# A change to a kernel

A Trainium2 kernel in Tile. Each change is traced through the code before it is run; then its result is given, and at the end why.

## The inputs

From the reference program:

~~~python
D_MODEL = 2048
BATCH = 1
SEQ = 256
DEPTH = 1
DEC_BATCH = 1
DEC_SEQ = 1024
PAST_LEN = 128
N_MEM = 256
D_MIX = D_MODEL
EPS = 1e-6
SSD_WIDTH = D_MIX // 2
SSD_HEAD_DIM = 64
SSD_HEADS = SSD_WIDTH // SSD_HEAD_DIM
SSD_GROUPS = 2
SSD_STATE = 128
SSD_CHUNK = 128
D_CONV = 5
CONV_CH = SSD_WIDTH + 2 * SSD_GROUPS * SSD_STATE
DT_MIN = 1e-3
DT_MAX = 1e-1
ATT_WIDTH = D_MIX // 4
ATT_HEAD_DIM = 64
ATT_HEADS = ATT_WIDTH // ATT_HEAD_DIM
ATT_KV_HEADS = 2
WINDOW = 128
BLOCK = 128
MEM_WIDTH = D_MIX - SSD_WIDTH - ATT_WIDTH
MEM_HEADS = 4
MEM_HEAD_DIM = MEM_WIDTH // MEM_HEADS
IN_SIZES = (CONV_CH, SSD_WIDTH, 2 * SSD_HEADS,
            ATT_HEADS * ATT_HEAD_DIM, ATT_KV_HEADS * ATT_HEAD_DIM, ATT_KV_HEADS * ATT_HEAD_DIM, ATT_WIDTH,
            MEM_WIDTH, MEM_WIDTH)
D_IN = sum(IN_SIZES)
kernel_name = 'hymba_bidir_ssd_swa_mem_encoder'
_drawn_inputs = setup_inputs
def setup_inputs(seed: int = 0) -> dict:
    key = jax.random.key(seed)
    ks = jax.random.split(key, 24)
    f32 = jnp.float32
    def nrm(k, shape, scale):
        return jax.random.normal(k, shape, f32) * scale
    u = jax.random.uniform(ks[8], (DEPTH, 2, SSD_HEADS), f32)
    dt0 = jnp.exp(u * (math.log(DT_MAX) - math.log(DT_MIN)) + math.log(DT_MIN))
    return {
        'x_prompt': nrm(ks[0], (BATCH, SEQ, D_MODEL), 1.0),
        'x_sample': nrm(ks[1], (DEC_BATCH, DEC_SEQ, D_MODEL), 1.0),
        'mem_prompt': nrm(ks[2], (BATCH, N_MEM, D_MODEL), 1.0),
        'mem_sample': nrm(ks[3], (DEC_BATCH, N_MEM, D_MODEL), 1.0),
        'norm_g': 1.0 + nrm(ks[4], (DEPTH, D_MODEL), 0.02),
        'w_in': nrm(ks[5], (DEPTH, D_MODEL, D_IN), D_MODEL ** -0.5),
        'conv_w': nrm(ks[6], (DEPTH, D_CONV, CONV_CH), D_CONV ** -0.5),
        'conv_b': nrm(ks[7], (DEPTH, CONV_CH), 0.02),
        'dt_bias': dt0 + jnp.log(-jnp.expm1(-dt0)),
        'a_log': jnp.log(jax.random.uniform(ks[9], (DEPTH, 2, SSD_HEADS), f32, minval=1.0, maxval=16.0)),
        'd_skip': 1.0 + nrm(ks[10], (DEPTH, SSD_HEADS), 0.02),
        'ssd_norm_g': 1.0 + nrm(ks[11], (DEPTH, SSD_WIDTH), 0.02),
        'q_norm_g': 1.0 + nrm(ks[12], (DEPTH, ATT_HEAD_DIM), 0.02),
        'k_norm_g': 1.0 + nrm(ks[13], (DEPTH, ATT_HEAD_DIM), 0.02),
        'sink': nrm(ks[14], (DEPTH, ATT_HEADS), 0.5),
        'mem_norm_g': 1.0 + nrm(ks[15], (DEPTH, D_MODEL), 0.02),
        'w_mem_kv': nrm(ks[16], (DEPTH, D_MODEL, 2 * MEM_WIDTH), D_MODEL ** -0.5),
        'mq_norm_g': 1.0 + nrm(ks[17], (DEPTH, MEM_HEAD_DIM), 0.02),
        'mk_norm_g': 1.0 + nrm(ks[18], (DEPTH, MEM_HEAD_DIM), 0.02),
        'w_out': nrm(ks[19], (DEPTH, D_MIX, D_MODEL), D_MIX ** -0.5),
    }
def setup_inputs(seed=0):
    import zlib
    import numpy as np
    out = dict(_drawn_inputs(seed))
    spreads = {}
    factors = {'norm_g': 3.399,
     'conv_b': 2.924,
     'd_skip': 8.0,
     'ssd_norm_g': 4.785,
     'q_norm_g': 8.0,
     'k_norm_g': 8.0,
     'sink': 8.0,
     'mem_norm_g': 8.0,
     'mq_norm_g': 8.0,
     'mk_norm_g': 8.0}
    for name, (base, spread) in spreads.items():
        noise = np.random.default_rng([zlib.crc32(name.encode()), seed]).standard_normal(out[name].shape)
        drawn = base * np.exp(spread * noise) if base else spread * noise
        out[name] = __import__('jax').numpy.asarray(drawn.astype(out[name].dtype))
    for name, factor in factors.items():
        out[name] = (out[name] * factor).astype(out[name].dtype)
    return out
~~~

## The kernel

This version passes the check below. Parts that the changes do not touch are left out, as marked.

~~~python
import math
from collections import deque
from contextlib import ExitStack
import concourse.bass as bass
import concourse.tile as tile
from concourse import mybir
from concourse.masks import make_identity
from concourse._compat import with_exitstack
F32 = mybir.dt.float32
F32R = mybir.dt.float32r
BF16 = mybir.dt.bfloat16
I32 = mybir.dt.int32
# ... lines 13 to 15 left out
AX = mybir.AxisListType
P = 128
D = 2048
KT = D // P
NT = 10
NS = 8
EPS = 1e-6
HP = (30, 100, 100)
MR = ((1.75, 0), (1.75, 0))
# ... lines 25 to 32 stand in the diff
@with_exitstack
def hymba_encoder_kernel(
    ctx: ExitStack,
    tc: tile.TileContext,
    x_prompt, x_sample, mem_prompt, mem_sample, dt_bias, a_log, d_skip, q_norm_g, k_norm_g, sink,
    mq_norm_g, mk_norm_g, x_turned, mem_turned, w_in_laid, w_in_pairs, w_mem_laid, w_out_laid, w_out_pairs, vecs,
    y_first, y_turned,
):
    nc = tc.nc
    V, A, G, T, S = nc.vector, nc.scalar, nc.gpsimd, nc.tensor, nc.sync
# ... lines 43 to 48 left out
    xp = ctx.enter_context(tc.tile_pool(name="xp", bufs=1))
    wp = ctx.enter_context(tc.tile_pool(name="wp", bufs=3))
    rp = ctx.enter_context(tc.tile_pool(name="rp", bufs=2))
    ev = ctx.enter_context(tc.tile_pool(name="ev", bufs=2))
    sm = ctx.enter_context(tc.tile_pool(name="sm", bufs=2))
# ... lines 54 to 60 left out
    def lconst(shape, name, dtype=F32):
        return cl.tile(shape, dtype, tag=name, name=name)
# ... lines 63 to 77 left out
    def dram(shape, name):
        return dr.tile(shape, F32, tag=name, name=name)
    xbc_d = dram([12, P, NT * P], "xbc_d")
    z_d = [[dram([P, 512], f"z{c}_{t}") for t in range(NT)] for c in range(2)]
    zT_d = [[dram([P, 4, 640], f"zT{c}_{g}") for g in range(2)] for c in range(2)]
# ... lines 83 to 90 stand in the diff
    mk_d = dram([P, 4, 256], "mk_d")
    ac_d = [dram([160, P], f"ac_{g}") for g in range(2)]
    mr_d = [dram([P, 512], f"mr_{i}") for i in range(4)]
    mv_d = dram([P, 4, 512], "mv_d")
    def rsqrt(dst, src, scale, n):
        G.tensor_scalar(out=dst, in0=src, scalar1=scale, scalar2=EPS, op0=ALU.mult, op1=ALU.add)
        G.tensor_tensor(out=dst, in0=dst, in1=mhalf[:, :n], op=ALU.pow)
    def hv(ap, n=8):
        return ap.rearrange("p (h d) -> p h d", h=n)
    def hb(ap, n, d):
        return ap.unsqueeze(2).broadcast_to([P, n, d])
# ... lines 102 to 104 left out
    def queue(lane, fn, ts):
        for t in ts:
            lanes[lane].append(((fn.__name__, t), fn(t)))
    marks = []
    def step(lane):
        name, gen = lane[0]
        try:
            with ExitStack() as st:
                for ins in marks:
                    st.enter_context(tc.issue_after(ins))
                next(gen)
        except StopIteration:
            lane.popleft()
            done.add(name)
    owed = [0.0, 0.0]
    def pump(rates):
        for i in range(2):
            owed[i] = owed[i] + rates[i] if lanes[i] else 0.0
        while max(owed) >= 1:
# ... lines 124 to 132 left out
    cur = {}
    pend, loaded = deque(), deque()
    last_load = [None]
    def new_quad(q):
        cur["H", q] = xp.tile([P, 4, 640], F32R, tag=f"xH{q}", name=f"xH{q}")
        cur["L", q] = xp.tile([P, 4, 640], F32R, tag=f"xL{q}", name=f"xL{q}")
    def fill_direct(q, j, src, gain=None, n=640, norm=False):
# ... lines 140 to 171 left out
    def w_out_rows(c):
        return w_laid(w_out_laid[c], 512)
    TURNED = [4 * q + m for q in (0, 2, 1, 3) for m in range(4)]
    PAIRED = [k + 8 * i for k in range(8) for i in range(2)]
    def block_tok(w, nt, evac, before_last=None, feats=range(KT), places=range(KT)):
        load, n = w
        last = len(feats) - 1
        ps = [acc.tile([P, 512], F32, tag="acc", name="acc") for _ in range(nt)]
        hls = {}
        for k in range(last + 1):
            raw = wp.tile([P, 512], F32, tag="wraw", name="wraw", bufs=RB)
            load(feats[k], raw[:, :n])
            with tc.high_priority(offset=HP[2]):
                h = wp.tile([P, 512], F32R, tag="wh", name="wh", bufs=WB)
                l = wp.tile([P, 512], F32R, tag="wl", name="wl", bufs=WB)
                wsplit(raw[:, :n], h[:, :n], l[:, :n])
            hls[k] = h, l
            if k == last - 1:
                continue
            if k == last and before_last is not None:
                before_last(k)
            for t in range(nt):
                for k_ in ((k - 1, k) if k == last else (k,)):
                    q, m = divmod(places[k_], 4)
                    h, l = hls[k_]
                    sh = cur["H", q][:, m, t * P:(t + 1) * P]
                    sl = cur["L", q][:, m, t * P:(t + 1) * P]
                    T.matmul(ps[t][:, :n], sh, h[:, :n], start=(k_ == 0), stop=False)
                    T.matmul(ps[t][:, :n], sh, l[:, :n], start=False, stop=False)
                    T.matmul(ps[t][:, :n], sl, h[:, :n], start=False, stop=(k_ == last))
                if k == last:
                    with tc.high_priority(offset=HP[0]):
                        evac(t, ps[t])
            if k == last:
                yield k - 1
            yield k
    def block_feat(name, evac):
        ps = [[acc.tile([P, 512], F32, tag="acc", name="acc") for _ in range(2)] for _ in range(2)]
# ... lines 210 to 240 left out
    def ev_gate(c, base):
        def f(i, ps):
            z = ev.tile([P, 512], F32, tag="evt" if i % 2 else "evu", name="zs")
            A.activation(z, ps, AF.Tanh, scale=0.5)
            V.scalar_tensor_tensor(out=z, in0=z, scalar=1.0, in1=ps, op0=ALU.add, op1=ALU.mult)
            S.dma_start(z_d[c][base + i], z)
        return f
    def ev_gateT(c, grp, f0):
        def f(fc, ps):
            z = ev.tile([P, 640], F32, tag="evu", name="zs")
            for b in range(2):
                zb, p = z[:, b * 320:b * 320 + 320], ps[b][:, :320]
                A.activation(zb, p, AF.Tanh, scale=0.5)
                V.scalar_tensor_tensor(out=zb, in0=zb, scalar=1.0, in1=p, op0=ALU.add, op1=ALU.mult)
            S.dma_start(zT_d[c][grp][:, f0 + fc, :], z)
        return f
    def ev_raw(dst, base):
        def f(i, ps):
            z = ev.tile([P, 512], F32, tag="evt" if i % 2 else "evu", name="qs")
            A.activation(z, ps, AF.Copy)
            S.dma_start(dst[base + i], z)
        return f
    def ev_dtkv(base):
        def f(i, ps):
            r = ev.tile([P, 288], F32, tag="evt" if i % 2 else "evu", name="kvraw")
            A.activation(r, ps[:, :288], AF.Copy)
            S.dma_start(kv_d[base + i], r)
        return f
    left = deque()
    def some_left():
        with ExitStack() as st:
            for ins in marks:
                st.enter_context(tc.issue_after(ins))
            left.popleft()()
    def conv_work(grp, fc, u):
# ... lines 276 to 278 left out
        def first_tap():
            c.append(ev.tile([P, 650], F32, tag="evt", name="c")[:, :n])
            A.activation(c[0], u[:, :n], AF.Identity, scale=cw[0], bias=vec[:, R_CB + fc:R_CB + fc + 1])
        def tap(k):
            if grp == 0 and k == 2:
                V.tensor_copy(carry[:, fc, :], u[:, 638:642])
            V.scalar_tensor_tensor(out=c[0], in0=u[:, k:k + n], scalar=cw[k], in1=c[0], op0=ALU.mult, op1=ALU.add)
        def silu():
            A.activation(u[:, :n], c[0], AF.Tanh)
        def last():
            V.scalar_tensor_tensor(out=u[:, :n], in0=u[:, :n], scalar=1.0, in1=c[0], op0=ALU.add, op1=ALU.mult)
# ... lines 290 to 302 left out
    def ev_conv(grp, f0):
        us = []
        def f(fc, ps):
            fc = f0 + fc
            u = ev.tile([P, 650], F32, tag="evu", name="u")
            V.tensor_copy(u[:, 0:4], carry[:, fc, :])
            V.memset(u[:, 388:392], 0.0)
            V.memset(u[:, 648:650], 0.0)
            A.activation(u[:, 4:324], ps[0][:, :320], AF.Copy)
            A.activation(u[:, 324:388], ps[1][:, :64], AF.Copy)
            A.activation(u[:, 392:648], ps[1][:, 64:320], AF.Copy)
            us.append(u)
# ... lines 315 to 321 stand in the diff
                yt = rp.tile([P, 640], F32, tag="ch", name="yt", bufs=CH)[:, :512]
            else:
# ... lines 324 to 330 stand in the diff
    def ev_mk(i, ps):
        kr = ev.tile([P, 512], F32, tag="evt" if i % 2 else "evu", name="mkr")
        A.activation(kr, ps, AF.Copy)
        S.dma_start(mr_d[i], kr)
    def ev_mv(i, ps):
        o = ev.tile([P, 512], F32, tag="evt" if i % 2 else "evu", name="mvo")
        A.activation(o, ps, AF.Copy)
        S.dma_start(mv_d[:, i, :], o)
    def mk_prep(i):
        kr = w2("mkr")
# ... lines 341 to 343 left out
        ss = sm.tile([P, 4], F32, tag="s4", name="ss", bufs=4)
        sq = w2("sq")
        rm = rx[:, 10 + i:11 + i]
        A.activation(sq, kr, AF.Square, scale=rm)
        V.reduce_sum(out=ss, in_=hv(sq, 4), axis=AX.X)
        r = sm.tile([P, 4], F32, tag="s4", name="r", bufs=4)
# ... lines 350 to 352 left out
        V.scalar_tensor_tensor(out=hv(kr, 4), in0=hv(kr, 4), scalar=rm, in1=hb(r, 4, P), op0=ALU.mult, op1=ALU.mult)
        V.tensor_mul(hv(kr, 4), hv(kr, 4), gm.unsqueeze(1).broadcast_to([P, 4, P]))
        yield
        yield
        ps = psum("pmk")
# ... lines 358 to 360 left out
        if i < 2:
            A.activation(mkH[:, :, c], hv(ps, 4), AF.Copy)
            V.tensor_sub(mkL[:, :, c], hv(ps, 4), mkH[:, :, c].bitcast(F32))
        else:
            o = w2("mko")
            A.activation(o, ps, AF.Copy)
            S.dma_start(mk_d[:, :, c], hv(o, 4))
        yield
    def mem_values(b):
        S.dma_start(mv, mv_d[:, 2 * b:2 * b + 2, :])
        yield
        yield
        for a in range(2):
            V.tensor_scalar(out=mv[:, a, :], in0=mv[:, a, :], scalar1=rx[:, 10 + 2 * b + a:11 + 2 * b + a],
# ... lines 375 to 383 stand in the diff
        yield
    def k_prep(t):
        r = w2("kr")[:, :P]
        S.dma_start(r, kv_d[t][:, 32:160])
        yield
        ss = sm.tile([P, 2], F32, tag="s2", name="kss", bufs=4)
        sq = w2("ksq")[:, :P]
        A.activation(sq, r, AF.Square)
        V.reduce_sum(out=ss, in_=hv(sq, 2), axis=AX.X)
        rr = sm.tile([P, 2], F32, tag="s2", name="krr", bufs=4)
        rsqrt(rr, ss, 1.0 / 64, 2)
# ... lines 395 to 397 left out
        V.tensor_mul(r3, r3, hb(rr, 2, 64))
        V.tensor_mul(r3, r3, gq.unsqueeze(1).broadcast_to([P, 2, 64]))
        kh = mp.tile([P, 4, 2, 64], F32R, tag="wa", name="kh", bufs=WA)
        for d in range(2):
            A.activation(kh[:, 0:2, d, :], r3, AF.Copy)
# ... lines 403 to 406 left out
        ps = psum("pk")
# ... lines 408 to 413 left out
        A.activation(kL[:, :, c], hv(ps[:, 256:], 2), AF.Copy)
# ... lines 415 to 423 left out
    def dt_prep(t0):
        grp = t0 // 5
# ... lines 426 to 436 left out
        e, s = [mp.tile([P, 512], F32, tag="xs", name=n, bufs=2)[:, :160] for n in "es"]
        w, l = [mp.tile([P, 512], F32, tag="ya", name=n, bufs=2)[:, :160] for n in "wl"]
        V.scalar_tensor_tensor(out=e, in0=x, scalar=-1.0, in1=x, op0=ALU.mult, op1=ALU.min)
        A.activation(e, e, AF.Exp)
        V.tensor_scalar(out=s, in0=e, scalar1=2.0, scalar2=None, op0=ALU.add)
        V.reciprocal(out=s, in_=s)
        V.tensor_mul(s, s, e)
        V.tensor_mul(w, s, s)
        V.tensor_scalar(out=e, in0=w, scalar1=1.0 / 17, scalar2=None, op0=ALU.mult)
        for c in (15, 13, 11, 9, 7, 5, 3):
            V.scalar_tensor_tensor(out=e, in0=e, scalar=1.0 / c, in1=w, op0=ALU.add, op1=ALU.mult)
        V.scalar_tensor_tensor(out=e, in0=e, scalar=1.0, in1=s, op0=ALU.add, op1=ALU.mult)
        V.tensor_scalar(out=e, in0=e, scalar1=2.0, scalar2=None, op0=ALU.mult)
        V.scalar_tensor_tensor(out=x, in0=x, scalar=0.0, in1=e, op0=ALU.max, op1=ALU.add)
# ... lines 451 to 454 left out
        V.tensor_scalar(out=w, in0=x, scalar1=1e-30, scalar2=None, op0=ALU.max)
        V.tensor_scalar(out=l, in0=w.bitcast(I32), scalar1=math.log(2.0) / 2 ** 23, scalar2=-126.957 * math.log(2.0),
                        op0=ALU.mult, op1=ALU.add)
# ... lines 458 to 460 left out
        G.affine_select(out=lower, in_=ones, compare_op=ALU.is_ge, fill=0.0, base=0,
                        pattern=[[-1, P]], channel_multiplier=1)
        yield
        ps = psum("pacs")
# ... lines 465 to 470 left out
        for _ in range(2):
# ... lines 472 to 477 left out
            V.scalar_tensor_tensor(out=l, in0=d, scalar=2.0, in1=l, op0=ALU.mult, op1=ALU.add)
        A.activation(flat(eacs_all), ac[:, 0:160], AF.Exp)
        A.activation(flat(cd_all), ac[:, 160:320], AF.Exp)
        V.tensor_sub(wj, l, ac[:, 0:160])
        V.tensor_add(dd, wj, ac[:, 160:320])
        A.activation(dd, dd, AF.Exp)
        yield
        ps = psum("pact")
# ... lines 486 to 488 left out
        A.activation(acT[:, :P], ps[:, :P], AF.Copy)
        A.activation(acT[:32, P:2 * P], ps[:32, P:2 * P], AF.Copy)
# ... lines 491 to 493 left out
    def attn(t):
# ... lines 495 to 497 left out
        nk = na * P
        d0 = (k0 - (t - 1)) * P
        s0 = k0 if t < 4 else k0 - 3
        grp, ti = divmod(t, 5)
        tc_ = slice(ti * P, (ti + 1) * P)
        q = w2("q")
        S.dma_start(q, q_d[t])
        yield
        sq = w2("sq")
        A.activation(sq, q, AF.Square)
        ss = sm.tile([P, 8], F32, tag="s8", name="qss", bufs=4)
# ... lines 509 to 514 stand in the diff
        V.tensor_mul(q3, q3, hb(r, 8, 64))
        yield
        qT = []
        for b in range(2):
            qh = mp.tile([P, 4, 2, 64], F32R, tag="wa", name="qh", bufs=WA)
            qb = q3[:, 4 * b:4 * b + 4, :]
            A.activation(qh[:, :, 0, :], qb, AF.Copy)
# ... lines 522 to 526 left out
                T.transpose(ps[:, a * P:(a + 1) * P].bitcast(F32R), qf[:, a * P:(a + 1) * P], identr)
            o = mp.tile([P, 512], F32R, tag="qT", name="qT", bufs=2)
            A.activation(o, ps, AF.Copy)
            qT.append(o)
# ... lines 531 to 562 stand in the diff
                                op0=ALU.mult, op1=ALU.mult)
            state_[rr] = lg
        def turn_(rr):
            lg = state_.pop(rr)
            if rr % 2 == 0:
                state_["pT"] = mp.tile([P, 2, 2, 384], F32, tag="pT", name="pT", bufs=1)
            pT = state_["pT"]
            for kv in range(2):
                pt = psum("ppt")
                for a in range(na):
                    T.transpose(pt[:, a * P:(a + 1) * P], lg[:, kv, a * P:(a + 1) * P], ident)
                A.activation(pT[:, kv, rr % 2, :nk], pt[:, :nk], AF.Copy)
        oT = w2("oT")
        def values(half):
            pT = state_.pop("pT")
            po = psum("po")
            for a in range(na):
                for kv in range(2):
                    T.matmul(hv(po[kv * 64:kv * 64 + 64, :2 * P], 2), v_all[:, s0 + a, kv * 64:kv * 64 + 64],
                             pT[:, kv, :, a * P:(a + 1) * P], start=(a == 0), stop=(a == na - 1))
# ... lines 583 to 607 left out
    def mem_attn(t):
        grp, ti = divmod(t, 5)
# ... lines 610 to 617 left out
        V.reduce_sum(out=ss, in_=hv(sq, 4), axis=AX.X)
# ... lines 619 to 621 left out
        ps = psum("pmq")
# ... lines 623 to 633 left out
        def scores(hp):
# ... lines 635 to 642 left out
            m = sm.tile([P, 2], F32, tag="m2", name="mm", bufs=10)
            V.reduce_max(out=m, in_=hv(ps, 2), axis=AX.X)
            V.scalar_tensor_tensor(out=m, in0=m, scalar=-1.0, in1=r[:, 2 * hp:2 * hp + 2], op0=ALU.mult, op1=ALU.mult)
            pr = mp.tile([P, 512], F32, tag="lg", name="mpr", bufs=2)
            den = sm.tile([P, 2], F32, tag="m2", name="mden", bufs=10)
            for j in range(2):
                A.activation(pr[:, j * 256:(j + 1) * 256], ps[:, j * 256:(j + 1) * 256], AF.Exp,
                             scale=r[:, 2 * hp + j:2 * hp + j + 1], bias=m[:, j:j + 1], accum_out=den[:, j:j + 1])
# ... lines 651 to 691 left out
    def wb(name, dtype=F32, shape=(P, 512)):
        return mp.tile(list(shape), dtype, tag="wb", name=name, bufs=WBB)
    def ssd_up(t):
        first = t in (0, NS)
        last = t in (NS - 1, NT - 1)
        tok = slice(t * P, (t + 1) * P)
# ... lines 698 to 705 left out
        for _ in range(6 if t == 0 else 8 if t == 4 else 3):
            yield
        ps = psum("pcb")
# ... lines 709 to 711 left out
        bth = mp.tile([P, 2, P], F32R, tag="btok", name="bth", bufs=1)
        btl = mp.tile([P, 2, P], F32R, tag="btl", name="btl", bufs=1)
        V.tensor_copy(bth, hv(ps[:, 256:512], 2))
        V.tensor_sub(btl, hv(ps[:, 256:512], 2), bth.bitcast(F32))
        cb = mp.tile([P, 2, P], F32, tag="cb", name="cb", bufs=1)
        A.activation(cb, hv(ps[:, :256], 2), AF.Copy)
        yield
        cd2 = wb("cd2", shape=(P, 2, P))
        V.tensor_mul(cd2, cb, ident.unsqueeze(1).broadcast_to([P, 2, P]))
        cbd = sm.tile([P, 2], F32, tag="s2", name="cbd", bufs=4)
        V.reduce_sum(out=cbd, in_=cd2, axis=AX.X)
        dco = sm.tile([P, 16], F32, tag="dco", name="dco", bufs=2)
        for g in range(2):
            c = slice(8 * g, 8 * g + 8)
            V.scalar_tensor_tensor(out=dco[:, c], in0=dt_all[:, t, 16 + 8 * g:24 + 8 * g], scalar=cbd[:, g:g + 1],
                                   in1=dskip[:, c], op0=ALU.mult, op1=ALU.add)
        mts = {}
        rows_ = {}
        def rows(q):
            rf = mp.tile([P, 512], F32, tag="rf", name="rf", bufs=2)
            mt = mp.tile([P, 512], F32, tag="rb", name="rb", bufs=RBB)
            r0 = 32 * (t % 5) + 4 * q
            for d, r in enumerate((rf, mt)):
# ... lines 735 to 737 left out
        xsT = []
        for g in range(2):
            ps = psum("pxs")
# ... lines 741 to 747 stand in the diff
            T.matmul(ps, bth[:, g, :], h, start=True, stop=False)
            T.matmul(ps, bth[:, g, :], l, start=False, stop=False)
            T.matmul(ps, btl[:, g, :], h, start=False, stop=True)
        ya = []
        for g in range(2):
            c = slice(g * 512, (g + 1) * 512)
            a = mp.tile([P, 512], F32, tag="ya", name="ya", bufs=2)
            ya.append(a)
            rows(g)
            if not last:
# ... lines 758 to 760 left out
                A.activation(fh, xf, AF.Copy)
# ... lines 762 to 769 left out
            if not first:
# ... lines 771 to 773 left out
                A.activation(bh, xb, AF.Copy)
# ... lines 775 to 808 left out
        def diag(g):
# ... lines 810 to 814 left out
            sk = wb("sk") if not first else ya[g]
# ... lines 816 to 871 left out
    def ssd_down(t):
        first = t in (0, NS)
        last = t in (NS - 1, NT - 1)
        tok = slice(t * P, (t + 1) * P)
# ... lines 876 to 884 left out
            z = mp.tile([P, 512], F32, tag="xs", name="zd", bufs=2)
# ... lines 886 to 916 left out
        G.tensor_scalar(out=rs, in0=rs, scalar1=0.5, scalar2=None, op0=ALU.mult)
# ... lines 918 to 937 left out
        A.activation(b, b, AF.Copy, scale=vec[:, R_SG + k:R_SG + k + 1])
# ... lines 939 to 951 left out
            rows[k] = [xp.tile([P, 8, 320], F32R, tag=f"x{n}{k - 4}", name=f"r{n}") for n in "HL"]
# ... lines 953 to 964 left out
    def beside_step(j):
        with ExitStack() as st:
            for ins in marks:
                st.enter_context(tc.issue_after(ins))
            for f, *args in sorted(plan.get(j, ()), key=lambda x: (x[0] is seven_load, x[1])):
                f(*args)
    def ev_pair(u):
# ... lines 972 to 976 left out
        def add(out, ps, x):
            V.tensor_tensor(out=out, in0=ps, in1=x, op=ALU.add)
        def f(p, ps):
            if p == 1:
                A.activation(w[:, 0], ps, AF.Copy)
                add(r0[:, 0], ps, r0[:, 0])
            elif p == 2:
                add(r0[:, 0], ps, r0[:, 0])
            elif p == 6:
                add(w[:, 0], ps, w[:, 0])
            elif p == 5:
                add(w[:, 1], ps, w[:, 0])
                add(r0[:, 1], w[:, 1], r0[:, 1])
                add(r1, w, r1)
            elif p == 3:
                add(r0[:, 1], ps, r0[:, 1])
                S.dma_start(hv(y_turned[rows_[0], :], 2), r0)
            elif p == 7:
                add(r1, ps.unsqueeze(1).broadcast_to([P, 2, 320]), r1)
                S.dma_start(y_turned[rows_[1], 320:], r1[:, 1])
            else:
                add(r1[:, 0], ps, r1[:, 0])
                S.dma_start(y_turned[rows_[1], :320], r1[:, 0])
# ... lines 1000 to 1019 left out
    def block_pair(src, u, rows_of, begin, lead=1):
        ps = {p: (acc.tile([P, 512], F32, tag="acc", name="acc") if i < 5 else psum("accm"))[:, :320]
              for i, p in enumerate(seven)}
        parts = {}
        for k in range(8):
# ... lines 1025 to 1038 left out
            ks = (6, 7) if k == 7 else (k,)
            for p, (i, m, c) in seven.items():
                for k_ in ks:
# ... lines 1042 to 1053 left out
    def rows_in(k, p, c):
# ... lines 1055 to 1057 left out
        return [cur[n, q][:, m, 320 * (p == 3):320 * (p == 3) + 320] for n in "HL"]
    def p_load(k, grp=0):
        raw[k] = [rp.tile([P, 640], F32, tag="ch", name=n, bufs=CH) for n in ("ra", "rb_")]
        for i in range(2):
            r = k + 8 * i
            S.dma_start(raw[k][i], x_turned[grp, r * P:(r + 1) * P, :])
    def p_scale(k, grp=0):
# ... lines 1065 to 1071 stand in the diff
            if j == 0:
                new_quad(q)
            h, l = cur["H", q][:, j, :], cur["L", q][:, j, :]
            A.activation(h, x, AF.Copy)
            V.tensor_sub(l, x, h.bitcast(F32))
    def p_fill(k):
        p_scale(k)
        p_rows(k, raw[k])
    again = {}
# ... lines 1081 to 1087 stand in the diff
        a, b = [hv(x, 2) for x in raw[k]]
        for o, x, y in ((a[:, 0], a[:, 1], a[:, 0]), (a[:, 1], b[:, 1], a[:, 1]), (b[:, 1], b[:, 1], a[:, 0]),
                        (b[:, 0], b[:, 0], b[:, 1])):
            V.tensor_sub(o, x, y)
    def p_split(k):
        tt[k] = h, l = [fin.tile([P, 4, 320], F32R, tag=f"{n}{k}", name=n) for n in ("tH", "tL")]
        for i, x in enumerate(raw.pop(k)):
            c = slice(2 * i, 2 * i + 2)
            A.activation(h[:, c], hv(x, 2), AF.Copy)
            V.tensor_sub(l[:, c], hv(x, 2), h[:, c].bitcast(F32))
    p_plan = {}
    for k in range(8):
        at = (9, 12, 15, 17, 20, 22, 25, 27)[k]
        sums_at = (at + 1, 32, 34)[max(0, k - 5)]
        for j, f in ((at - 2, p_load), (at, p_fill), (sums_at, p_sums), (sums_at + 1, p_split)):
            p_plan.setdefault(j, []).append((f, k))
# ... lines 1104 to 1114 left out
    for k in range(8):
        at = (3, 6, 9, 12, 15, 17, 19, 21)[k]
        for j, f in ((at - 2, lambda k: p_load(k, 1)), (at, lambda k: p_scale(k, 1)), (at + 1, p_sums), (at + 2, p_split)):
            t_plan.setdefault(j, []).append((f, k))
    for k, at in enumerate((25, 27, 29, 31, 32, 33, 35, 37)):
        for j, f in ((at - 2, r_load), (at, r_fill)):
            t_plan.setdefault(j, []).append((f, k))
# ... lines 1122 to 1146 left out
            def f(p, ps):
                nonlocal w
                if p == 1:
                    w = fin.tile([P, 2, 320], F32, tag="xst", name="yu")
                    A.activation(w[:, 0], ps, AF.Copy)
                elif p == 2:
                    V.tensor_add(r0[:, 0], ps, w[:, 0])
                elif p == 6:
                    V.tensor_add(w[:, 0], ps, w[:, 0])
                elif p == 5:
                    V.tensor_add(w[:, 1], ps, w[:, 0])
                elif p == 3:
                    for a, b, c in second:
                        V.tensor_add(tiles[0][:, c:c + b - a], ps[:, a:b], w[:, 1, a:b])
                elif p == 7 and len(second) == 1:
                    V.tensor_tensor(out=r1, in0=ps.unsqueeze(1).broadcast_to([P, 2, 320]), in1=w, op=ALU.add)
                elif p == 7:
                    V.tensor_add(r1[:, 0], ps, w[:, 0])
                    for a, b, c in second:
                        V.tensor_add(tiles[1][:, c:c + b - a], ps[:, a:b], w[:, 1, a:b])
                else:
                    V.tensor_add(r1[:, 0], ps, r1[:, 0])
                    left.extend(work(kind, f0, tiles, grp))
# ... lines 1170 to 1173 left out
    def gate_left(c, f0, rs, grp):
        th = []
        def tanhs():
            for r in rs:
                th.append(ev.tile([P, 640], F32, tag="evt", name="th"))
                A.activation(th[-1], r[:, :640], AF.Tanh, scale=0.5)
        def last(i):
            V.scalar_tensor_tensor(out=th[i], in0=th[i], scalar=1.0, in1=rs[i][:, :640], op0=ALU.add, op1=ALU.mult)
            S.dma_start(zT_d[c][grp][:, f0 + i, :], th[i])
        return [tanhs, lambda: last(0), lambda: last(1)]
    def stats(tiles, place, ahead=4, group=None):
# ... lines 1185 to 1187 left out
        for g in range(0, n, group):
            m = min(group, n - g)
            for i in range(m + ahead):
                if i >= ahead:
                    t, c = divmod(g + i - ahead, 4)
                    if c == 0:
                        s4 = sm.tile([P, 4], F32, tag="s4", name="xs4", bufs=4)
                    x = pieces.pop(g + i - ahead)
                    A.activation(x, x, AF.Square, accum_out=s4[:, c:c + 1])
                    if c == 3:
                        r = rx[:, tiles[t][1]:tiles[t][1] + 1]
                        V.reduce_sum(out=r, in_=s4, axis=AX.X)
# ... lines 1200 to 1206 left out
    def x_stats(_):
        yield from stats([(xrow(t), t) for t in range(5)],
                         lambda i: ev.tile([P, 512], F32, tag="evt" if i % 2 else "evu", name="xst"))
    def stage_stats():
        yield from stats([(xrow(t), t) for t in range(5, 10)] + [(mrow(i), 10 + i) for i in range(4)],
                         lambda i: fin.tile([P, 512], F32, tag="xst", name="sst"), ahead=1, group=3)
    def run(gen, rates, after=None, hold=0, lag=2, extra=None):
# ... lines 1214 to 1229 stand in the diff
                pump(rates)
            if extra is not None:
                extra(k)
    def part(fn, *a, **kw):
        return lambda: fn(*a, **kw)
    def x_rows(grp):
        yield
        yield
        for o, n in ((0, 4), (4, 1)):
            ps = psum("prx")
            for i in range(n):
                t = 5 * grp + o + i
# ... lines 1242 to 1249 stand in the diff
            return [part(fill_direct, q, j, oT_d[q][grp][:, j, :],
                         gain=None if q < 2 else vec[:, R_SG + 4 * (q - 2) + j:R_SG + 4 * (q - 2) + j + 1])
                    for j in range(4)]
        return f
    def refill_mem(q):
        return [part(fill_direct, (0, 2, 1, 3)[q], j, mem_turned[(4 * q + j) * P:(4 * q + j + 1) * P, :],
                     gain=vec[:, R_MG + 4 * q + j:R_MG + 4 * q + j + 1], n=512) for j in range(4)]
    def distances(_):
        disti = mp.tile([P, 512], I32, tag="wa", name="disti", bufs=WA)[:, :384]
        dist = w2("dist")[:, :384]
        G.iota(disti, pattern=[[-1, 384]], base=128, channel_multiplier=1)
# ... lines 1261 to 1280 stand in the diff
        yield
        yield
# ... lines 1283 to 1288 stand in the diff
    vec = const([P, R_N], "vec")
    A.dma_start(vec, vecs)
    warm = sm.tile([P, 1], F32, tag="warm", name="warm", bufs=1)
    A.activation(warm, one, AF.Exp)
    zero = ev.tile([P, 256], F32, tag="evt", name="zero")
    V.memset(zero, 0.0)
    for _ in range(5):
        T.matmul(psum("warm")[:, :256], zero[:, :P], zero, start=True, stop=True)
    first = refill_mem(0)
    for _ in first[0]():
        pass
    w_mk = w_mem_rows(0)
    pend.extend(first[1:] + [u for q in range(1, 4) for u in refill_mem(q)])
    queue(0, x_stats, [0])
    queue(0, x_rows, [0])
    run(block_tok(w_mk, 4, ev_mk, places=TURNED), MR[0], hold=8)
    V.tensor_scalar(out=vec[:, R_CB:], in0=vec[:, R_CB:], scalar1=0.5, scalar2=None, op0=ALU.mult)
    run(block_tok(w_mem_rows(1), 4, ev_mv, places=TURNED), MR[1], extra=p_step)
    run(block_tok(w_in_rows("q"), 5, ev_raw(q_d, 0), feats=PAIRED, places=PAIRED), (0, 0),
        extra=lambda k: p_step(16 + k))
# ... lines 1309 to 1314 stand in the diff
            for k in block_pair(w_in_pairs, u, rows_in, ev_seven(*unit, grp), lead=2):
                if k in (0, 2, 4, 5, 7):
                    next(squares, None)
                owe = owe + (1.4 if k < 7 else 0.0) if left else 0.0
                while owe >= 1:
                    owe -= 1
                    if left:
# ... lines 1322 to 1327 stand in the diff
    for _ in x_rows(1):
        pass
    def left_and(f):
        def g(k):
            if left:
                some_left()
            f(k)
        return g
    run(block_tok(w_in_rows("kv"), 5, ev_dtkv(0)), (0, 0), extra=left_and(t_step))
    run(block_tok(w_in_rows("mq"), 5, ev_raw(mq_d, 0), feats=PAIRED, places=PAIRED), (0, 0),
        extra=left_and(lambda k: t_step(16 + k)))
# ... lines 1339 to 1341 left out
    mp = beside.enter_context(tc.tile_pool(name="mp", bufs=2))
    upper = lconst([P, P], "upper")
    G.affine_select(out=upper, in_=ones, compare_op=ALU.is_ge, fill=0.0, base=0,
                    pattern=[[1, P]], channel_multiplier=-1)
    kT = lconst([P, 2, 7 * P], "kT", F32R)
    kL = lconst([P, 2, 7 * P], "kL", F32R)
    v_all = lconst([P, 7, P], "v_all")
    dt_all = lconst([P, NT, 32], "dt_all")
    eacs_all = lconst([P, NT, 32], "eacs_all")
    cd_all = lconst([P, NT, 32], "cd_all")
    wj_all = lconst([P, 6, 32], "wj_all")
    dd_all = lconst([P, 6, 32], "dd_all")
    state = lconst([P, 1024], "state")
# ... lines 1355 to 1363 stand in the diff
    queue(1, vectors, [0])
    queue(1, dt_prep, [0])
    queue(1, ssd_up, range(4))
    queue(0, distances, [0])
    queue(0, values_in, [0])
    queue(0, k_prep, range(5))
    queue(0, attn, range(4))
# ... lines 1371 to 1379 stand in the diff
    queue(0, mem_attn, range(5))
    queue(0, attn, range(5, 10))
    queue(1, dt_prep, [5])
    queue(1, ssd_up, range(4, 8))
# ... lines 1384 to 1413 stand in the diff
                        step(x)
                beside.close()
# ... lines 1416 to 1422 stand in the diff
        for k in block_pair(w_out_pairs, u, rows_out, ev_pair):
            if u == 0 and k < 3:
                beside_step(16 + k)
def _blocks():
    import numpy as np
    r = np.arange
    out = [("kv", np.r_[C_DT:C_DT + 32, C_K:C_K + 256], True)]
    out += [(n, r(c, c + 512), True) for n, c in (("q", C_Q), ("mq", C_MQ), ("z0", C_Z), ("z1", C_Z + 512))]
# ... lines 1431 to 1439 left out
_INS = ['x_prompt', 'x_sample', 'mem_prompt', 'mem_sample', 'dt_bias', 'a_log', 'd_skip', 'q_norm_g', 'k_norm_g',
        'sink', 'mq_norm_g', 'mk_norm_g', 'x_turned', 'mem_turned', 'w_in_laid', 'w_in_pairs', 'w_mem_laid', 'w_out_laid',
        'w_out_pairs', 'vecs']
_OUTS = [((640, 2048), 'float32'), ((2048, 640), 'float32')]
def kernel(**inputs):
# ... lines 1445 to 1453 left out
    inputs['w_in_laid'] = _np.concatenate([
        (w[:, c] if tok_ else w[:, c].reshape(8, 2, P, 256).transpose(0, 2, 1, 3)).ravel() for _, c, tok_ in _blocks()])
# ... lines 1456 to 1469 left out
    for name in _INS:
        a = _np.ascontiguousarray(inputs[name])
        arrays[f"in_{name}_dram"] = a
        args.append(nc.dram_tensor(f"in_{name}_dram", a.shape, _mybir.dt.from_np(a.dtype), kind="ExternalInput").ap())
    for i, (shape, dtype) in enumerate(_OUTS):
        dt = _mybir.dt.from_np(_np.dtype(dtype))
        args.append(nc.dram_tensor(f"out_{i}_dram", shape, dt, kind="ExternalOutput").ap())
# ... lines 1477 to 1481 left out
~~~

## The check

Each version is built for the chip and then run in the instruction-level simulator with its race detector on. The run must end, and the outputs must be finite and agree with the reference within bounds. A version can fail by a data race, a semaphore race, a deadlock, NaN or inf, wrong values, a read of memory that it has not written, or a refusal by the build. The simulator fills memory that was never written with NaN and refuses most reads of bytes that still belong to an earlier tile. Tile gives a tile its slot at its first write; tiles of one tag take their slots in the order in which the code first writes them, while other ready work may be reordered; a deadlock over slots is found when the kernel is built.

## Change 1, to the kernel above

~~~diff
--- before.py
+++ after.py
@@ -25,8 +25,8 @@
 SCR = 1024
 CH, WB, RB, WA, WBB = 4, 3, 4, 5, 4
 RBB = 3
-RATES = {'kv': (2.0, 2.0), 'q': (3.1, 3.3), 'mq': (3.1, 3.3), 'z1': (3.1, 3.3), 'z0': (3.1, 3.3), 'o': (3.1, 3.6)}
-NEG = -1e30
+RATES = {'kv': (1.8, 2.4), 'q': (2.95, 3.25), 'mq': (2.95, 3.25), 'z1': (2.95, 3.25), 'z0': (2.95, 3.25), 'oa': (2.5, 4.0), 'o': (3.6, 3.7)}
+FAR = 1e30
 UNITS = (0, 4, 1, 5, 2, 6, 7, 3, 8, 9)
 C_X, C_Z, C_DT, C_Q, C_K, C_V, C_ZA, C_MQ, C_ZM = 0, 1536, 2560, 2592, 3104, 3232, 3360, 3872, 4384
 R_G, R_MG, R_SG, R_CB, R_CW, R_N = 0, 16, 32, 40, 52, 112
@@ -83,8 +83,9 @@
     q_d = [dram([P, 512], f"q_{t}") for t in range(NT)]
     mq_d = [dram([P, 512], f"mq_{t}") for t in range(NT)]
     kv_d = [dram([P, 288], f"kv_{t}") for t in range(NT)]
-    xs_d = [[dram([P, 640], f"xs{g}_{k}") for k in range(KT)] for g in range(2)]
-    ym_d = [[dram([P, 512], f"ym{c}_{t}") for t in range(5)] for c in range(4)]
+    xs_d = [dram([P, 640], f"xs_{k}") for k in range(KT)]
+    ym_d = [[dram([P, 512], f"ym{c}_{t}") for t in range(5)] for c in range(2)]
+    xhl_d = [[dram([P, 4, 640], f"x{n}_{q}") for n in "HL"] for q in range(4)]
     oT_d = [[dram([P, 4, 640], f"oT{c}_{g}") for g in range(2)] for c in range(4)]
     yp_d = [dram([P, 1024], f"yp_{t}") for t in range(NT)]
     sb_d = [dram([P, 1024], f"sb_{t}") for t in range(NT)]
@@ -315,7 +316,7 @@
             if len(us) == 2:
                 left.extend(conv_two(*[conv_work(grp, f0 + i, us[i]) for i in range(2)]))
         return f
-    def ev_out(c, part):
+    def ev_out(c, part=None):
         c0 = c * 512
         def f(t, ps):
             if t in (0, 3):
@@ -324,7 +325,7 @@
                 yt = ev.tile([P, 512], F32, tag="evt" if t == 2 else "evu", name="yt")
             S.dma_start(yt, ym_d[c][t] if part else xrow(t)[:, c0:c0 + 512])
             V.tensor_add(yt, ps, yt)
-            S.dma_start(y_first[t * P:(t + 1) * P, c0:c0 + 512] if part else ym_d[c][t], yt)
+            S.dma_start(ym_d[c][t] if part == 0 else y_first[t * P:(t + 1) * P, c0:c0 + 512], yt)
         return f
     def w2(name):
         return mp.tile([P, 512], F32, tag="wa", name=name, bufs=WA)
@@ -375,9 +376,13 @@
                             scalar2=None, op0=ALU.mult)
         yield
     def mem_swap(_):
+        ks = []
         for b in range(2):
-            k = w2("mki")
-            S.dma_start(hv(k, 2), mk_d[:, 2 * b:2 * b + 2, :])
+            ks.append(w2("mki"))
+            S.dma_start(hv(ks[b], 2), mk_d[:, 2 * b:2 * b + 2, :])
+        yield
+        yield
+        for b, k in enumerate(ks):
             hh = mkH[:, 2 * b:2 * b + 2, :]
             A.activation(hh, hv(k, 2), AF.Copy)
             V.tensor_sub(mkL[:, 2 * b:2 * b + 2, :], hv(k, 2), hh.bitcast(F32))
@@ -509,6 +514,7 @@
         V.reduce_sum(out=ss, in_=hv(sq), axis=AX.X)
         r = sm.tile([P, 8], F32, tag="s8", name="qr", bufs=4)
         rsqrt(r, ss, 1.0 / 64, 8)
+        G.tensor_tensor(out=r, in0=r, in1=steep, op=ALU.mult)
         for _ in range(3):
             yield
         q3 = hv(q)
@@ -531,32 +537,24 @@
         z = w2("za")
         S.dma_start(hv(z, 4), zT_d[0][grp][:, :, tc_])
         yield
-        sk8 = sinkb.rearrange("p (v r) -> p r v", v=2)
+        ns8 = nsink.rearrange("p (v r) -> p r v", v=2)
         state_ = {}
         def scores(rr):
-            lg = mp.tile([P, 2, 384], F32, tag="lg", name="lg", bufs=2)
+            lg = mp.tile([P, 2, 385], F32, tag="lg", name="lg", bufs=2)
+            G.tensor_copy(lg[:, :, nk:nk + 1], ns8[:, rr, :].unsqueeze(2))
+            nm = sm.tile([P, 2], F32, tag="m2", name="nm", bufs=10)
             for kv in range(2):
                 h = 4 * kv + rr
                 ps = psum("psc")
                 st = qT[kv][:, rr * P:(rr + 1) * P]
                 T.matmul(ps[:, :nk], st, kT[:, kv, s0 * P:s0 * P + nk], start=True, stop=False)
                 T.matmul(ps[:, :nk], st, kL[:, kv, s0 * P:s0 * P + nk], start=False, stop=True)
-                V.scalar_tensor_tensor(out=lg[:, kv, :nk], in0=ndist[:, d0:d0 + nk], scalar=2.0 ** -(h + 1),
-                                       in1=ps[:, :nk], op0=ALU.mult, op1=ALU.add)
-            m = sm.tile([P, 2], F32, tag="m2", name="m", bufs=10)
-            V.reduce_max(out=m, in_=lg[:, :, :nk], axis=AX.X)
-            sk = sk8[:, rr, :]
-            nm = sm.tile([P, 2], F32, tag="m2", name="nm", bufs=10)
-            V.tensor_max(m, m, sk)
-            V.tensor_scalar(out=nm, in0=m, scalar1=-1.0, scalar2=None, op0=ALU.mult)
-            es = sm.tile([P, 2], F32, tag="m2", name="es", bufs=10)
-            V.tensor_add(es, sk, nm)
-            A.activation(es, es, AF.Exp)
+                V.tensor_tensor_reduce(out=lg[:, kv, :nk], in0=pdist[:, d0:d0 + nk], in1=ps[:, :nk], scale=2.0 ** -(h + 1),
+                                       scalar=nsink[:, h:h + 1], op0=ALU.add, op1=ALU.min, accum_out=nm[:, kv:kv + 1])
             den = sm.tile([P, 2], F32, tag="m2", name="den", bufs=10)
             for kv in range(2):
-                A.activation(lg[:, kv, :nk], lg[:, kv, :nk], AF.Exp, bias=nm[:, kv:kv + 1],
+                A.activation(lg[:, kv, :nk + 1], lg[:, kv, :nk + 1], AF.Exp, scale=-1.0, bias=nm[:, kv:kv + 1],
                              accum_out=den[:, kv:kv + 1])
-            V.tensor_add(den, den, es)
             V.reciprocal(out=den, in_=den)
             for kv in range(2):
                 V.tensor_scalar(out=lg[:, kv, :nk], in0=lg[:, kv, :nk], scalar1=den[:, kv:kv + 1], scalar2=0.5,
@@ -741,7 +739,7 @@
             for j in range(4):
                 T.transpose(ps[:, j * P:(j + 1) * P].bitcast(F32R), xc[g][:, j, :], identr)
             xt = mp.tile([P, 512], F32, tag="xs", name="xs", bufs=2)
-            V.tensor_copy(xt, ps)
+            A.activation(xt, ps, AF.Copy)
             xsT.append(xt)
             yield
         def into(ps, g, h, l):
@@ -1065,7 +1063,8 @@
         for i, x in enumerate(raw[k]):
             r = k + 8 * i
             V.scalar_tensor_tensor(out=x, in0=x, scalar=vec[:, R_G + r:R_G + r + 1], in1=rbc, op0=ALU.mult, op1=ALU.mult)
-            S.dma_start(xs_d[grp][r], x)
+            if grp:
+                S.dma_start(xs_d[r], x)
     def p_rows(k, tiles):
         for i, x in enumerate(tiles):
             q, j = divmod(k + 8 * i, 4)
@@ -1081,7 +1080,7 @@
     def r_load(k):
         again[k] = [rp.tile([P, 640], F32, tag="ch", name=n, bufs=CH) for n in ("ra", "rb_")]
         for i in range(2):
-            S.dma_start(again[k][i], xs_d[1][k + 8 * i])
+            S.dma_start(again[k][i], xs_d[k + 8 * i])
     def r_fill(k):
         p_rows(k, again.pop(k))
     def p_sums(k):
@@ -1214,16 +1213,18 @@
         for k in gen:
             if after is not None and k % 4 == 3:
                 pend.extend(after(k // 4))
-            if hold:
+            if hold > 0:
                 for _ in range(2 if k < KT - 4 else 0):
                     if pend:
                         u = pend.popleft()()
                         next(u)
                         next(u)
             else:
-                if loaded and (len(loaded) == lag or not pend or k >= KT - 4):
+                if hold < 0:
+                    pass
+                elif loaded and (len(loaded) == lag or not pend or k >= KT - 4):
                     next(loaded.popleft())
-                if pend and k < KT - 4:
+                if hold == 0 and pend and k < KT - 4:
                     loaded.append(pend.popleft()())
                     next(loaded[-1])
             if k >= hold:
@@ -1242,8 +1243,16 @@
                 T.matmul(ps[:, i * P:(i + 1) * P], rx[:, t:t + 1].broadcast_to([P, P]), ident, start=True, stop=True)
             V.tensor_copy(rbc[:, o * P:(o + n) * P], ps[:, :n * P])
         yield
-    def refill_x(grp):
-        return lambda q: [part(fill_direct, q, j, xs_d[grp][4 * q + j]) for j in range(4)]
+    def keep_x(q, i, j):
+        S.dma_start(xhl_d[q][i][:, j:j + 2, :], cur["HL"[i], q].bitcast(F32)[:, j:j + 2, :])
+    def fill_whole(q, i, j):
+        if i == 0 and j == 0:
+            new_quad(q)
+        S.dma_start(cur["HL"[i], q].bitcast(F32)[:, j:j + 2, :], xhl_d[q][i][:, j:j + 2, :])
+        yield
+        yield
+    def refill_x(q):
+        return [part(fill_whole, q, i, j) for j in (0, 2) for i in range(2)]
     def refill_o(grp):
         def f(q):
             need((attn, mem_attn, ssd_down, ssd_down)[q], range(grp * 5, grp * 5 + 5))
@@ -1261,20 +1270,20 @@
         yield
         yield
         V.tensor_copy(dist, disti)
-        V.scalar_tensor_tensor(out=dist, in0=dist, scalar=-1.0, in1=dist, op0=ALU.mult, op1=ALU.min)
-        G.affine_select(out=dist, in_=dist, compare_op=ALU.is_ge, fill=NEG, base=0,
+        V.scalar_tensor_tensor(out=dist, in0=dist, scalar=-1.0, in1=dist, op0=ALU.mult, op1=ALU.max)
+        G.affine_select(out=dist, in_=dist, compare_op=ALU.is_ge, fill=FAR, base=0,
                         pattern=[[1, 384]], channel_multiplier=-1)
-        G.affine_select(out=dist, in_=dist, compare_op=ALU.is_ge, fill=NEG, base=256,
+        G.affine_select(out=dist, in_=dist, compare_op=ALU.is_ge, fill=FAR, base=256,
                         pattern=[[-1, 384]], channel_multiplier=1)
         yield
         yield
-        V.tensor_copy(ndist, dist)
+        V.tensor_copy(pdist, dist)
         yield
     def vectors(_):
         gk, gmk = w2("gk")[:, :64], w2("gmk")[:, :P]
         for t, a in ((dtb, dt_bias.rearrange("o a h -> (o a h)")), (gm, mq_norm_g[0]), (gmk, mk_norm_g[0]),
                      (gq, q_norm_g[0]), (gk, k_norm_g[0]), (aneg, a_log.rearrange("o a h -> (o a h)")),
-                     (dskip, d_skip[0]), (sinkb, sink[0])):
+                     (dskip, d_skip[0]), (nsink, sink[0])):
             S.dma_start(t, a.partition_broadcast(P))
             if t is gmk or t is aneg:
                 yield
@@ -1283,6 +1292,9 @@
         V.scalar_tensor_tensor(out=gq, in0=gq, scalar=64 ** -0.5, in1=gk, op0=ALU.mult, op1=ALU.mult)
         V.scalar_tensor_tensor(out=gm, in0=gm, scalar=P ** -0.5, in1=gmk, op0=ALU.mult, op1=ALU.mult)
         yield
+        V.tensor_scalar(out=nsink, in0=nsink, scalar1=-1.0, scalar2=None, op0=ALU.mult)
+        for h in range(8):
+            G.memset(steep[:, h:h + 1], -2.0 ** (h + 1))
         A.activation(aneg, aneg, AF.Exp)
         V.tensor_scalar(out=aneg, in0=aneg, scalar1=-1.0, scalar2=None, op0=ALU.mult)
         yield
@@ -1309,6 +1321,7 @@
     units = [(i // 2, i % 2 * 2) if i < 4 else (None, 2 * (i - 4)) for i in UNITS]
     squares = stage_stats()
     owe = 0.0
+    keep = [(q, i, j) for q in range(4) for i in range(2) for j in (0, 2)]
     def pairs_in(grp, extra):
         nonlocal owe
         for u, unit in enumerate(units):
@@ -1322,6 +1335,8 @@
                         some_left()
                 if u == 0:
                     extra(32 + k)
+                elif grp == 0 and keep:
+                    keep_x(*keep.pop(0))
     pairs_in(0, p_step)
     for _ in squares:
         pass
@@ -1355,9 +1370,9 @@
     mkH = lconst([P, 4, 256], "mkH", F32R)
     mkL = lconst([P, 4, 256], "mkL", F32R)
     mv = lconst([P, 2, 512], "mv")
-    ndist = lconst([P, 384], "ndist", BF16)
+    pdist = lconst([P, 384], "pdist", BF16)
     gq, gm = lconst([P, 64], "gq"), v_all[:, 6, :]
-    dskip, sinkb = lconst([P, 16], "dskip"), lconst([P, 8], "sinkb")
+    dskip, nsink, steep = lconst([P, 16], "dskip"), lconst([P, 8], "nsink"), lconst([P, 8], "steep")
     dtb, aneg = lconst([P, 32], "dtb"), lconst([P, 32], "aneg")
     def tok(name, i, evac, after=None, extra=None, hold=0):
         run(block_tok(w_in_rows(name), 5, evac), RATES[name], after, extra=extra, hold=hold)
@@ -1371,9 +1386,11 @@
     queue(0, mk_prep, range(4))
     queue(0, mem_values, [0])
     def first_steps(k):
-        while left and k > 2:
-            some_left()
+        for _ in range(1 if k < 4 else 2):
+            if left:
+                some_left()
     tok("kv", 1, ev_dtkv(5), extra=first_steps, hold=4)
+    assert not left
     queue(0, values_in, [1])
     queue(0, k_prep, range(5, 10))
     queue(0, attn, [4])
@@ -1384,30 +1401,38 @@
     tok("q", 1, ev_raw(q_d, 5))
     tok("mq", 1, ev_raw(mq_d, 5))
     tok("z0", 1, ev_gate(0, 5))
-    tok("z1", 1, ev_gate(1, 5), refill_x(0))
+    tok("z1", 1, ev_gate(1, 5), refill_x)
     tok("z0", 0, ev_gate(0, 0))
-    queue(1, ssd_down, range(7, -1, -1))
+    queue(1, ssd_down, range(7, 4, -1))
+    tok("z1", 0, ev_gate(1, 0), lambda q: refill_o(0)(q) if q < 2 else [])
+    queue(1, ssd_down, range(4, -1, -1))
     queue(1, ssd_up, range(8, 10))
     queue(1, ssd_down, range(9, 7, -1))
-    tok("z1", 0, ev_gate(1, 0), lambda q: refill_o(0)(q) if q < 2 else [])
     queue(0, mem_attn, range(5, 8))
     queue(0, mem_swap, [0])
     queue(0, mem_values, [1])
     queue(0, mem_attn, range(8, 10))
-    for c in range(4):
-        run(block_tok(w_out_rows(c), 5, ev_out(c, 0), feats=range(8), places=range(8)), RATES["o"],
-            (lambda q: refill_o(0)(q + 2)) if c == 2 else None)
-    for c in range(4):
-        j0 = 8 * c - 16
-        rest = range(8, KT)
-        for k in block_tok(w_out_rows(c), 5, ev_out(c, 1), before_last=lambda _: beside_step(j0 + 6), feats=rest, places=rest):
-            if c == 0:
-                for _ in range(2):
-                    if loaded:
-                        next(loaded.popleft())
-                    elif pend:
-                        loaded.append(pend.popleft()())
-                        next(loaded[-1])
+    def fills(n):
+        for _ in range(n):
+            if loaded and (len(loaded) == 2 or not pend):
+                next(loaded.popleft())
+            elif pend:
+                loaded.append(pend.popleft()())
+                next(loaded[-1])
+    def late_rows(c, part_):
+        def f(k):
+            if c == 1 and not part_ and k in (5, 7):
+                pend.extend(refill_o(0)(2 + (k == 7)))
+            fills(3)
+        return f
+    halves = [range(8), range(8, KT)]
+    for c, part_ in ((0, 0), (1, 0), (0, 1), (1, 1)):
+        h = halves[part_]
+        run(block_tok(w_out_rows(c), 5, ev_out(c, part_), feats=h, places=h), RATES["o" if part_ else "oa"], hold=-1,
+            extra=late_rows(c, part_))
+    for c in (2, 3):
+        j0 = 16 * c - 48
+        for k in block_tok(w_out_rows(c), 5, ev_out(c), before_last=lambda _: beside_step(j0 + 14)):
             if j0 + k == -7:
                 for x in lanes:
                     while x:
@@ -1416,7 +1441,7 @@
                 fin = ctx.enter_context(tc.tile_pool(name="fin", bufs=2))
             if j0 + k < -7:
                 pump(RATES["o"])
-            if k != 6:
+            if k != 14:
                 beside_step(j0 + k)
     weight_sums(w_out_pairs, 0)
     for u in range(8):
~~~

### Trace

1. The diff in order.
- `RATES` changes and gains 'oa'. `NEG` becomes `FAR = 1e30`.
- DRAM: `xs_d` keeps one group, `ym_d` has two columns, and `xhl_d` is new: 4 quads × H, L.
- `ev_out`: `part` may be None.
- `mem_swap`: two tiles of tag `wa` load first, then are used.
- `attn`: `r` is multiplied by `steep`. `scores` uses `tensor_tensor_reduce`, `lg` is 385 wide, and fewer `m2` tiles are taken.
- `ssd_up`: the PSUM copy moves to ScalarE.
- `p_scale`, `r_load`: `xs_d` is written and read for group 1 only.
- `run`: new `hold < 0` branch. `keep_x` and `fill_whole` are new, and `refill_x` moves whole H/L halves.
- `distances`, `vectors`: `pdist`, `nsink`, `steep`.
- `first_steps` spreads out `left`, with an assert. The order of `ssd_down` and of the output blocks changes.

2. `scores`, the algebra. `steep[:, h]` is -2^(h+1), so `ps` holds -2^(h+1)·s. If the sum is scaled before the reduce, `lg` becomes 2^-(h+1)·dist − s, the negated logit. The old code had 2^-(h+1)·ndist + s with ndist = −dist, so the values match. The min starts from `nsink`, so `nm` is −max(logit, sink). `scale=-1.0, bias=nm` gives exp(logit − max). Column `nk` holds −sink, so it adds exp(sink − max) to `den`. The old `es` and its add are covered by that. Power-of-two factors round nothing away, and the in-window distances 0..128 are exact in BF16.

3. Masked entries: 1e30·2^-8 is still huge and finite. exp of its negative is 0, so no inf arises. `is_ge` with `fill=FAR` keeps the same bands. `op0=ALU.max` of −d and d gives |d|, positive as needed.

4. Operands of the new instructions. `tensor_tensor_reduce` has one PSUM input, `ps`, and one SBUF input; the PSUM page of the Trainium skill allows VectorE one tensor input from PSUM. Whether the builder takes `nsink[:, h:h + 1]` as `scalar` is not shown. It remains a risk. The GpSimd operations touch `r`, `steep`, `nsink` and `lg`, all in SBUF.

5. Are `steep` and `nsink` written before they are read? `vectors` is first in lane 1. `attn` comes in lane 0 behind `distances`, `values_in` and five `k_prep`. `steep` and `nsink` come in the step after `gq`, which `k_prep` already needs. Lane 1 also advances faster in 'kv' (2.4 against 1.8). The writes are emitted first.

6. `lg` at width 385: `turn_` reads only blocks of 128 up to `nk`. With `nk` = 384, column 384 is the last of 385, in bounds. Each slot of the tag grows by 8 bytes before padding, and `steep` adds 32 bytes. `m2` demand falls from four tiles to two.

7. `mem_swap` holds two `wa` tiles of 5, both written at once by DMA and freed by the second loop. The mkH writes come after mem_attn(7) in lane order, so Tile orders them.

8. `keep_x`. There are 16 entries, one per yielded k from u = 1 in group 0, so the first few units suffice. By then `cur` holds group 0: `p_fill` ran at plan steps 9..27, inside the mv and q runs. The group-1 `r_fill` steps belong to `t_step`, which starts after `pairs_in(0)`. Each entry copies two of the four rows of H or L, and (i, j) covers i 0,1 and j 0,2, the whole quad.

9. `fill_whole` during z1(5). At k = 3 four units for quad 0 enter; one loads per k. Quad 0 loads at k = 3..6, quad 1 at 7..10, quad 2's first at 11. From k = 12 nothing more loads. In z0(0) the remaining seven load at k = 0..6, while quad 2 is first read at k = 8 and quad 3 at 12. `new_quad` runs on (i, j) = (0, 0), the first unit in the list order, after the old quad's matmuls were emitted. Two `next` calls meet two yields, so no StopIteration escapes.

10. Dtype: both DMAs bitcast to F32, so no cast is asked of a non-GpSimd queue, as the DMA page requires. The bytes were rounded when first written as F32R, so values match. Whether a builder check wants F32R operands to have an F32R producer is not shown.

11. z1(0) then pushes oT quads 0 and 1: units load at k = 3..10 and the last second step is at k = 12. Nothing is left in `loaded`. All `attn` and `mem_attn` tasks 0..4 are queued by then. ssd_down keeps 7..0 order, then ssd_up 8, 9, then 9, 8.

12. Output part 0, places 0..7, yields k = 0..5, 6, 7. For c = 1, k = 5 pushes quad 2. fills(3) loads u0, u1, finishes u0; k = 6 loads u2, finishes u1, loads u3; k = 7 pushes quad 3, finishes u2, loads v0, finishes u3. Part 1 for c = 0 reads quad 2 at once: complete. After k = 0 it loads v1, finishes v0, loads v2; k = 1 finishes v1, loads v3, finishes v2; k = 2 finishes v3. Quad 3 is read at position 4. Closed.

13. `ev_out`: part 0 reads `xrow` and writes `ym_d`; part 1 reads `ym_d` and writes `y_first`; None reads `xrow` and writes `y_first`. c is 0 or 1 wherever `ym_d` is indexed.

14. c = 2, 3: j0 is −16 and 0, so j runs −16..15 as before, with j = −7 at c = 2, k = 9. `before_last` takes j0 + 14 and k = 14 is skipped. Each step runs once.

15. Do `rows[k]` tiles with tag `x{n}{k-4}` take a quad still being read? All four quads are now read in c = 3, quad 0 until j = 3 and quad 1 until j = 7, where before quads 0 and 1 were free earlier. The plan's times are in lines left out. A late release would delay the first write; no printed matmul of block c = 3 depends on `rows`. No cycle is visible.

16. `first_steps`: up to 4 + 24 = 28 pops; before the evacuations at the last k, 24. With the two convolutions of the last unit, 18 closures are left, so they finish at k = 10. ssd_up(0..3) reads tokens below 512, which group 1 does not write; ssd_up(4) is queued after the assert.

17. The `ssd_up` copy is fp32 PSUM to SBUF, legal on ScalarE. `p_scale` writes `xs_d` only for group 1, before `r_load` reads it.

18. Weighing: no printed line fails. The riskiest new access is the refill of the quads through `xhl_d`, closed by the unit order and the `new_quad` guard in `fill_whole`. Residual risks are a build refusal over the new reduce or the F32R producer, and slot waits on the quads. The forecast is a pass.

Verdict before the run: it passes the check (chance of passing: 75 in 100).

### Result

The version passed the check.

## Why change 1 passed

A near version produced NaN or inf:

~~~text
NonfiniteError: z1_4_113 has 65536 nan elements, 100%
~~~

From that version to this one:

~~~diff
--- before.py
+++ after.py
@@ -26,5 +26,5 @@
 CH, WB, RB, WA, WBB = 4, 3, 4, 5, 4
 RBB = 3
-RATES = {'kv': (1.8, 2.4), 'q': (2.95, 3.4), 'mq': (2.95, 3.4), 'z1': (2.95, 3.4), 'z0': (2.95, 3.4), 'oa': (3.0, 4.2), 'o': (3.6, 3.0)}
+RATES = {'kv': (1.8, 2.4), 'q': (2.95, 3.25), 'mq': (2.95, 3.25), 'z1': (2.95, 3.25), 'z0': (2.95, 3.25), 'oa': (2.5, 4.0), 'o': (3.6, 3.7)}
 FAR = 1e30
 UNITS = (0, 4, 1, 5, 2, 6, 7, 3, 8, 9)
@@ -1404,8 +1404,9 @@
     tok("z1", 1, ev_gate(1, 5), refill_x)
     tok("z0", 0, ev_gate(0, 0))
-    queue(1, ssd_down, range(7, -1, -1))
+    queue(1, ssd_down, range(7, 4, -1))
+    tok("z1", 0, ev_gate(1, 0), lambda q: refill_o(0)(q) if q < 2 else [])
+    queue(1, ssd_down, range(4, -1, -1))
     queue(1, ssd_up, range(8, 10))
     queue(1, ssd_down, range(9, 7, -1))
-    tok("z1", 0, ev_gate(1, 0), lambda q: refill_o(0)(q) if q < 2 else [])
     queue(0, mem_attn, range(5, 8))
     queue(0, mem_swap, [0])
~~~

The easiest break was in the queue order. `ev_gate(1, 0)` stores `z1_0` to `z1_4` only when `tok("z1", 0, ...)` reaches its last k, because `evac` runs `if k == last`. While that block runs, `pump` advances lane 1.

The near version queued `ssd_down` for 7 down to 0 before the block. A fast enough lane could therefore trace `ssd_down(4)`'s read of `z1_4` before the store. Tile derives its dependencies from traced accesses, so a read traced before the write gets no wait on it and sees never-written memory. The message names exactly `z1_4`, 65536 elements = 128 × 512, all NaN. That the reader is the `zd` tile is likely, since its DMA line is left out.

The change puts `queue(1, ssd_down, range(4, -1, -1))` after `tok("z1", 0, ...)`. Only chunks 7, 6 and 5 can run during the block, and their z1 rows came from `tok("z1", 1, ev_gate(1, 5), ...)`. Order now protects the read, whatever `RATES` says.

The starting kernel also queued 7 to 0 ahead of the block. What protected it was likely pace alone: a lane 1 rate of 3.3 against 3.4. The drop to 3.25 by itself was not run.

On a chip. No chip run of this version is shown, and a pass in the simulator leaves that open.

The trace in hindsight. The forecast was right, but no step reached this risk. Step 11 recorded only that "ssd_down keeps 7..0 order" and never asked who writes `z1_4` before `ssd_down(4)` reads it; the split queue was passed over. The step 12 schedule, recounted, holds, and so do the 28 and 24 pops of step 16. One step is false in a detail: step 3 credits `op0=ALU.max`, but the `distances` line has `op0=ALU.mult` and `op1=ALU.max`; its result, |d|, stands. The pass settles step 4's doubt about `scalar=nsink[:, h:h + 1]` and step 10's about F32R producers as far as the build goes, and step 15's slot worry for this version. Steps 15 and 16 leaned on left-out lines (the release plan and the closures in `conv_work`).

To carry over. When work interleaved by rate is queued before the block that stores its DRAM input, check that each reader is traced after that store: Tile gives no wait on a write traced later.
